# Transformer layer with windowed and differential attention, cross-attention and MLP

A Trainium2 kernel in Tile, and a series of changes to it. Each change is traced through the code, then its result is given.

The kernel runs one layer over 2048 tokens: normalised projections with rotary tables, differential and sliding-window attention, an output projection, cross-attention to a 256-row memory, and an MLP. TensorE mostly multiplies operands that `split` or `slab` cuts into a high and a low float32r part, accumulating in the eight PSUM banks tagged `s`, `t` and `o`; ScalarE and VectorE evacuate PSUM and, with GpSimd, scale and normalise. Phases hand data on through DRAM tiles such as `qk_d`, `v_d`, `ow_d`, `od_d` and `kv_d`, made from pool `dp`. SBUF tiles share slots by tag (`main` 36, `stage` 6, `out` 3), and a slot passes on when every accessor of the earlier tile is done. Waits are generated from the recorded reads and writes of each tile, DRAM tiles included, and `behind` adds issue-order edges for loads and transposes.

## The inputs

The reference program's inputs, by name, type and shape:

~~~text
x: float32 [1, 2048, 1024]
mem: float32 [1, 256, 1024]
positions: int32 [1, 2048]
g_mix: float32 [1, 1024]
w_in: float32 [1, 1024, 2304]
sinks: float32 [1, 8]
lambda_q1: float32 [1, 64]
lambda_k1: float32 [1, 64]
lambda_q2: float32 [1, 64]
lambda_k2: float32 [1, 64]
g_diff: float32 [1, 128]
w_out: float32 [1, 1024, 1024]
g_cross: float32 [1, 1024]
g_mem: float32 [1, 1024]
w_cq: float32 [1, 1024, 1024]
w_ckv: float32 [1, 1024, 2048]
w_co: float32 [1, 1024, 1024]
g_mlp: float32 [1, 1024]
w_up: float32 [1, 1024, 4096]
w_down: float32 [1, 4096, 1024]
g_final: float32 [1024]
~~~

## The kernel

This version passes the check below. Parts that the changes do not touch are left out, as marked.

~~~python
import math
from contextlib import ExitStack
import numpy as np
import concourse.bass as bass
import concourse.tile as tile
from concourse import mybir
from concourse.masks import make_identity
F32 = mybir.dt.float32
F32R = mybir.dt.float32r
BF16 = mybir.dt.bfloat16
I32 = mybir.dt.int32
AF = mybir.ActivationFunctionType
ALU = mybir.AluOpType
AX = mybir.AxisListType
P = 128
S = 2048
D = 1024
NT = S // P
DT = D // P
HD = 64
EPS = 1e-5
NEG = -3.0e38
MEM = 256
LAM_INIT = 0.8 - 0.6 * math.exp(-0.3 * 0)
MAGIC_ROUND = 12582912.0
TWO_PI = 2.0 * math.pi
# ... lines 27 to 31 left out
UP = (True, False, True, False)
CHUNKS = (3, 2, 1, 0)
POOL = ((1, 1), (3, 1))
WHOLE = (0, 2, 4, 6)
COLUMNS_PER_UNIT = 16 / 28
AHEAD, WOUT = 3, 28
MAIN, STAGE, SLAB, W2, WIN, W2O = 36, 6, 4, 8, 5, 3
BANKS = dict(s=4, t=2, o=2)
SPLIT = ((1, 0, 1, 0, 1, 0, 1, 0), (1, 1, 1, 0, 1, 1, 1, 0), (1, 0, 0, 1, 0, 0, 1, 0))
def f(t):
    return t.bitcast(F32)
def whole(j):
    return j // 2 in WHOLE
class K:
    def main(self, shape=(P, D), dtype=F32R, name="main"):
        return self.main_pool.tile(list(shape), dtype, name=name, tag="main", bufs=MAIN)
    def stage(self, shape=(P, D), dtype=F32, name="stage"):
        return self.stage_pool.tile(list(shape), dtype, name=name, tag="stage", bufs=STAGE)
    def w4(self, shape=(P, D), dtype=F32, name="w4"):
        return self.work_pool.tile(list(shape), dtype, name=name, tag="w4", bufs=SLAB)
    def w2(self, shape=(P, 512), dtype=F32, name="w2"):
        return self.work_pool.tile(list(shape), dtype, name=name, tag="w2", bufs=W2)
    def win(self, shape=(P, 512), dtype=F32, name="win"):
        return self.work_pool.tile(list(shape), dtype, name=name, tag="win", bufs=WIN)
    def w2o(self, shape=(P, 512), dtype=F32, name="w2o"):
        return self.work_pool.tile(list(shape), dtype, name=name, tag="out", bufs=W2O)
    def ps(self, tag, shape=(P, 512), name="ps"):
        return self.psum_pool.tile(list(shape), F32, name=name, tag=tag, bufs=BANKS[tag])
    def bank(self, i, name="ps"):
        return self.ps("ssssttoo"[i], name=name)
    def small(self, shape, name, dtype=F32, bufs=3):
        return self.tiny_pool.tile(list(shape), dtype, name=name, tag=name, bufs=bufs)
    def behind(self, inst, other):
        info = mybir.DependencyInfo(mybir.DependencyClass.NoSync, mybir.DependencyReason.DATA)
        self.tc.add_manual_dep(inst.ins, other.ins.name, info, reason="order")
    def load(self, dst, src, behind=None, chain="stage"):
        inst = self.nc.sync.dma_start(dst, src)
        for x in (self.last_load.get(chain), behind):
            if x is not None:
                self.behind(inst, x)
        self.last_load[chain] = inst
    def slab(self, src, hi=None, lo=None, eng="gpsimd", behind=None, chain="stage"):
        nc = self.nc
        wf = self.stage(name="wf")
        self.load(wf, src, behind, chain)
        if hi is None:
            hi, lo = self.w4(dtype=F32R, name="wh"), self.w4(dtype=F32R, name="wl")
        nc.scalar.copy(hi, wf)
        getattr(nc, eng).tensor_tensor(lo, wf, f(hi), op=ALU.subtract)
        return hi, lo
# ... lines 82 to 96 left out
    def split(self, hi, lo, src, scale=None):
        nc = self.nc
        if scale is None:
            nc.scalar.copy(hi, src)
            nc.vector.tensor_tensor(lo, src, f(hi), op=ALU.subtract)
        else:
            nc.scalar.activation(hi, src, AF.Copy, scale=scale)
            nc.vector.scalar_tensor_tensor(lo, src, scale, f(hi), op0=ALU.mult, op1=ALU.subtract)
    def rsqrt_mean(self, ss, n, out):
# ... lines 106 to 109 left out
        else:
            v, y, t = (self.tiny_pool.tile([p, w], F32, name=x, tag=f"{x}{w}", bufs=1) for x in ("rs_v", "rs_y", "rs_t"))
# ... lines 112 to 119 left out
    def square_into(self, total, x, first, eng="gpsimd"):
        nc = self.nc
        if first:
            nc.scalar.activation(total, x, AF.Square)
        else:
            sq = self.win(list(x.shape), name="sq")
            nc.scalar.activation(sq, x, AF.Square)
            getattr(nc, eng).tensor_tensor(total, total, sq, op=ALU.add)
    def token_rsqrt(self, totals, out):
        nc = self.nc
        n = out.shape[1]
        col = self.ps("o", [P, n], name="col")
        for i in range(n):
            for x, tot in enumerate(totals):
                nc.tensor.matmul(
                    col[:, i : i + 1], tot[:, P * i : P * i + P], self.ones, start=(x == 0), stop=(x == len(totals) - 1)
                )
        self.rsqrt_mean(col, D, out)
    def row_rsqrt(self, total, out):
        row = self.ps("o", name="row")
        self.nc.tensor.matmul(row, self.ones.broadcast_to([P, P]), total, start=True, stop=True)
        self.rsqrt_mean(row, D, out)
    def rows(self, cols, tag):
        n = cols.shape[1]
        row = self.ps(tag, [P, P * n], name="row")
        for i in range(n):
            self.nc.tensor.matmul(
                row[:, P * i : P * i + P], cols[:, i : i + 1].broadcast_to([P, P]), self.ident, start=True, stop=True
            )
        return row
def constants(k, pool):
    nc = k.nc
    k.ident = pool.tile([P, P], F32, name="ident")
    make_identity(nc, k.ident)
    k.identb = pool.tile([P, P], BF16, name="identb")
    nc.scalar.copy(k.identb, k.ident)
    k.gv = pool.tile([P, 48], F32, name="gv")
    k.load(k.gv, k.a["gvec"])
    k.g_mix, k.g_cross, k.g_mem, k.g_mlp, k.g_final = (k.gv[:, 8 * i : 8 * i + 8] for i in range(5))
    k.g_diff, k.inv_freq, k.sgn, k.qk_scale = (k.gv[:, 40 + i : 41 + i] for i in range(4))
def phase_in(k, pool):
    nc, tc, a = k.nc, k.tc, k.a
    with ExitStack() as es:
        wp = es.enter_context(tc.tile_pool(name="in_w", bufs=1, reuse_waits="tile"))
        small = lambda dt=F32R, name="a": wp.tile([P, 512], dt, name=name, tag="a", bufs=16)
        part = lambda name: wp.tile([P, 512], F32R, name=name, tag="b", bufs=3)
        ss = k.small([P, NT], "ss0", bufs=1)
        rstd = k.small([P, NT], "rstd0", bufs=1)
        wvh = [wp.tile([P, 640], F32R, name=f"wvh{d}", tag="a", bufs=16) for d in range(DT)]
        wvl = [wp.tile([P, 640], F32R, name=f"wvl{d}", tag="a", bufs=16) for d in range(DT)]
        hh, hl = [], []
        for c in range(4):
            hh.append([k.main([P, 2, 512], name="hh") for _ in range(4)])
            hl.append([k.main([P, 2, 512], name="hl") for _ in range(4)])
        hs = lambda h, c, d: h[c][d // 2][:, d % 2]
        def v_out(j, pv):
            r = rstd[:, j : j + 1]
            vs = k.small([P, P], "vs", bufs=2)
            w = P if whole(j) else 2 * P
            for n in range(2):
                nc.scalar.activation(vs[:, 64 * n : 64 * n + 64], pv[n][:, 0:64], AF.Copy, scale=r)
                dif = pv[n][:, 64:320]
                vr = part("vr")
                if whole(j):
                    nc.scalar.activation(f(vr)[:, :256], dif, AF.Copy, scale=r)
                else:
                    v4 = vr.rearrange("p (h x e) -> p h x e", h=2, x=2)
                    k.split(v4[:, :, 0], v4[:, :, 1], dif.rearrange("p (h e) -> p h e", h=2), r)
                nc.sync.dma_start(
                    k.v_d[2 * n : 2 * n + 2, :, j, :w].rearrange("h p e -> p h e"),
                    f(vr)[:, : 2 * w].rearrange("p (h e) -> p h e", h=2),
                )
            nc.sync.dma_start(k.vs_d[:, j, :], vs)
        for c in range(4):
            cs = slice(512 * c, 512 * c + 512)
            for d in range(0, DT, 2):
                xs = k.stage([P, 2, 512], name="xs")
                k.load(xs, a["xT"][d * P : d * P + 2 * P, cs].rearrange("(t p) n -> p t n", p=P))
                for y in range(2):
                    dd = d + y
                    if c == 0:
                        wv = k.stage([P, 640], name="wv")
                        k.load(wv, a["w_v"][dd * P : dd * P + P, :])
                    k.split(hs(hh, c, dd), hs(hl, c, dd), xs[:, y], k.g_mix[:, dd : dd + 1])
                    if c == 0:
# ... lines 205 to 229 left out
        def slab(n):
            wf = k.stage(name="wf")
            k.load(wf, a["w_qk"][n])
            hi, lo = [small(name="wh") for _ in range(2)], [small(name="wl") for _ in range(2)]
            for i in range(2):
                src = wf[:, 512 * i : 512 * i + 512]
                nc.scalar.copy(hi[i], src)
                nc.gpsimd.tensor_tensor(lo[i], src, f(hi[i]), op=ALU.subtract)
            return hi, lo
        def project(w, c, bank):
            pa = k.bank(bank, name="pa")
            for d in range(DT):
                for i, (s_, m_) in enumerate(((w[0], hh), (w[0], hl), (w[1], hh))):
                    nc.tensor.matmul(
                        pa,
                        s_[d // 4][:, P * (d % 4) : P * (d % 4) + P],
                        hs(m_, c, d),
                        start=(d == 0 and i == 0),
                        stop=(d == DT - 1 and i == 2),
                    )
            return pa
        def halves():
            t = k.main([P, 2, 512], F32, name="rot")
            return t[:, 0], t[:, 1]
        def spill(o, hi, scale, store):
            k.split(hi.bitcast(F32R), o.bitcast(F32R), o, scale)
            store((hi, o))
        order = (4, 5, 0, 1, 2, 3)
        w = slab(12)
        ahead = [slab(2 * order[0]), slab(2 * order[0] + 1)]
        tab = [k.stage([P, 2, 512], name="tab") for _ in range(4)]
        for c in range(4):
            for i in range(2):
                for j in range(4):
                    k.load(tab[c][32 * j : 32 * j + 32, i], k.cs_d[i, :, 512 * c : 512 * c + 512])
            pr = k.rows(rstd[:, 4 * c : 4 * c + 4], "t")
            for i in range(2):
                nc.vector.tensor_tensor(tab[c][:, i], pr, tab[c][:, i], op=ALU.mult)
        memory_norm(k, small)
        for c in range(4):
            cs = slice(512 * c, 512 * c + 512)
            cos, sin = tab[c][:, 0], tab[c][:, 1]
            pa = project(w, c, c)
            (m1, m2), (sw, hi) = halves(), halves()
            nc.vector.tensor_tensor(m1, pa, cos, op=ALU.mult)
            nc.vector.tensor_tensor(m2, pa, sin, op=ALU.mult)
            nc.sync.dma_start(sw[0:64, :], m2[64:128, :])
            nc.sync.dma_start(sw[64:128, :], m2[0:64, :])
            nc.vector.scalar_tensor_tensor(m1, sw, k.sgn, m1, op0=ALU.mult, op1=ALU.add)
            def store(t, cs=cs):
                for x in range(2):
                    for hf in range(2):
                        nc.sync.dma_start(k.qk_d[6][:, x, 32 * hf : 32 * hf + 32, cs], t[x][64 * hf : 64 * hf + 64])
            spill(m1, hi, 1.0, store)
        for x, n in enumerate(order):
            scale = k.qk_scale if n < 4 else HD**-0.5
            (wa, wb), ahead = ahead, []
            for c in range(4):
                if x + 1 < len(order) and c < 2:
                    ahead.append(slab(2 * order[x + 1] + c))
                cs = slice(512 * c, 512 * c + 512)
                cos, sin = tab[c][:, 0], tab[c][:, 1]
                pa, pb = project(wa, c, c), project(wb, c, 4 + c)
                (ac, bs), (as_, bc) = halves(), halves()
                nc.vector.tensor_tensor(ac, pa, cos, op=ALU.mult)
                nc.vector.tensor_tensor(as_, pa, sin, op=ALU.mult)
                nc.vector.tensor_tensor(bs, pb, sin, op=ALU.mult)
                nc.gpsimd.tensor_tensor(ac, ac, bs, op=ALU.subtract)
                nc.vector.tensor_tensor(bc, pb, cos, op=ALU.mult)
                nc.gpsimd.tensor_tensor(bc, bc, as_, op=ALU.add)
                for hf, (o, hi) in enumerate(((ac, bs), (bc, as_))):
                    def store(t, hf=hf, n=n, cs=cs):
                        for x in range(2):
                            nc.sync.dma_start(k.qk_d[n][:, x, 32 * hf : 32 * hf + 32, cs], t[x])
                    spill(o, hi, scale, store)
def rope_tables(k):
    nc, a = k.nc, k.a
    pi = k.stage([P, 512], I32, name="pi")
    for q in range(4):
        k.load(pi[32 * q : 32 * q + 32, :], a["positions"][:, 512 * q : 512 * q + 512].broadcast_to([32, 512]))
    an = k.stage([P, 512], F32, name="an")
    t = k.stage([P, 512], F32, name="rt")
    nc.vector.tensor_copy(an, pi)
    nc.vector.tensor_scalar(an, an, k.inv_freq, None, op0=ALU.mult)
    for m in (4096.0, 1.0):
        nc.vector.tensor_scalar(t, an, 1.0 / (m * TWO_PI), MAGIC_ROUND, op0=ALU.mult, op1=ALU.add)
        nc.vector.tensor_scalar(t, t, -MAGIC_ROUND, None, op0=ALU.add)
        for cc in (C1, C2, C3):
            nc.vector.scalar_tensor_tensor(an, t, -m * cc, an, op0=ALU.mult, op1=ALU.add)
    t2 = k.stage([P, 512], F32, name="rt2")
    nc.vector.scalar_tensor_tensor(t, an, -1.0, an, op0=ALU.mult, op1=ALU.max)
    nc.vector.tensor_scalar(t, t, -1.0, 0.5 * math.pi, op0=ALU.mult, op1=ALU.add)
    nc.scalar.activation(t2, t, AF.Sin)
    for q in range(4):
        nc.sync.dma_start(k.cs_d[0, :, 512 * q : 512 * q + 512], t2[32 * q : 32 * q + 32, :])
    for side, op in ((math.pi, ALU.min), (-math.pi, ALU.max)):
        nc.vector.tensor_scalar(t, an, -1.0, side, op0=ALU.mult, op1=ALU.add)
        nc.vector.tensor_tensor(an, an, t, op=op)
    nc.scalar.activation(t, an, AF.Sin)
    for q in range(4):
        nc.sync.dma_start(k.cs_d[1, :, 512 * q : 512 * q + 512], t[32 * q : 32 * q + 32, :])
def attention_constants(k, pool):
    nc, a = k.nc, k.a
    temp = k.stage(name="temp")
    mf, lam, pr = temp[:, :P], temp[:, P : 3 * P].rearrange("p (a b) -> p a b", b=HD), temp[:, 3 * P : 4 * P].rearrange("p (a b) -> p a b", b=HD)
    sm, ex = temp[:, 512:514], temp[:, 514:516]
    k.tri = pool.tile([P, P], BF16, name="tri")
# ... lines 337 to 341 left out
    above = pool.tile([P, 2, P], F32, name="above")
# ... lines 343 to 347 left out
    k.ones = pool.tile([P, 1], F32, name="ones")
    nc.gpsimd.memset(k.ones, 1.0)
    k.sink = pool.tile([P, 8], F32, name="sink")
    k.load(k.sink, a["sinks"].broadcast_to([P, 8]))
    k.nsink = pool.tile([P, 8], F32, name="nsink")
    nc.vector.tensor_scalar(k.nsink, k.sink, -1.0, None, op0=ALU.mult)
    k.load(temp[:, P : 3 * P], a["lambdas"].broadcast_to([P, 4 * HD]))
    nc.vector.tensor_tensor(pr, lam[:, 0:2, :], lam[:, 2:4, :], op=ALU.mult)
    nc.vector.tensor_reduce(sm, pr, axis=AX.X, op=ALU.add)
    nc.scalar.activation(ex, sm, AF.Exp)
    k.nlam = pool.tile([P, 1], F32, name="nlam")
    nc.vector.tensor_tensor(k.nlam, ex[:, 1:2], ex[:, 0:1], op=ALU.subtract)
    nc.vector.tensor_scalar(k.nlam, k.nlam, -LAM_INIT, None, op0=ALU.add)
def phase_attention(k, mt):
    nc = k.nc
    kv, sw, started, turned = {}, {}, {}, []
    def load_kv(h, j, behind):
        cs = slice(512 * j, 512 * j + 512)
        kt = k.main([P, 2, 512], name="kt")
        k.load(f(kt), k.qk_d[h][2:4, :, :, cs].rearrange("m x f t -> (x f) m t"), behind, "main")
        v = k.main(name="v")
        vp = []
        for i in range(2):
# ... lines 371 to 373 left out
            k.load(u, k.v_d[h, :, t : t + 2, :w], chain="main")
            vp.append(u if whole(t) else u.bitcast(F32R).rearrange("p t (x e) -> p t x e", x=2))
        kv[h, j] = kt, vp
    def softmax(i, h, s, res):
# ... lines 378 to 380 left out
        qs = slice(256 * s, 256 * s + 256)
        qv = k.qk_d[h][0:2, :, :, qs]
        q = k.main([P, 2, 2, 256], name="q")
        behind = started.get(i - AHEAD)
# ... lines 385 to 393 left out
        for j, w in enumerate(chunks):
            kt = kv[h, j][0]
            for t in range(2):
# ... lines 397 to 400 left out
                for c in range(2):
# ... lines 402 to 407 left out
                    if last:
                        nc.tensor.matmul(sc[:, u - P : u], k.identb, k.tri, start=False, stop=True)
                    nc.vector.tensor_reduce(nm[:, t, j, c : c + 1], sc[:, :u], axis=AX.X, op=ALU.max, negate=True)
                    nc.scalar.activation(
                        p[:, c, :u], sc[:, :u], AF.Exp, bias=nm[:, t, j, c : c + 1], accum_out=l[:, t, j, c : c + 1]
# ... lines 413 to 416 left out
                yield
        res.append((h, s, chunks, pt, nm, l))
    def weigh(h, s, chunks, pt, nm, l):
        nch = len(chunks)
# ... lines 421 to 423 left out
        if nch > 1:
            bm = k.small([P, 2, 1, 2], "bm")
            nc.vector.tensor_reduce(bm.rearrange(swap), nm.rearrange(swap), axis=AX.X, op=ALU.min)
            nc.vector.tensor_tensor(sc, bm.broadcast_to([P, 2, nch, 2]), nm, op=ALU.subtract)
            nc.scalar.activation(sc, sc, AF.Exp)
            nc.vector.tensor_tensor(l, l, sc, op=ALU.mult)
            nc.vector.tensor_reduce(r.rearrange(swap), l.rearrange(swap), axis=AX.X, op=ALU.add)
            nc.vector.reciprocal(r, r)
        else:
            nc.vector.reciprocal(r, l)
        nc.vector.tensor_scalar(r[:, :, :, 1], r[:, :, :, 1], k.nlam, None, op0=ALU.mult)
        if nch > 1:
            nc.vector.tensor_tensor(sc, sc, r.broadcast_to([P, 2, nch, 2]), op=ALU.mult)
        else:
            sc = r
        each = [(j, t, *pt[t, j]) for j in range(nch) for t in range(2)]
        for j, t, p, u in each:
            nc.gpsimd.tensor_tensor(p[:, 1, :u], p[:, 1, :u], sc[:, t, j, 1:2].broadcast_to([P, u]), op=ALU.mult)
            if (j, t) in POOL:
                nc.gpsimd.tensor_tensor(p[:, 0, :u], p[:, 0, :u], sc[:, t, j, 0:1].broadcast_to([P, u]), op=ALU.mult)
                nc.gpsimd.tensor_tensor(p[:, 0, :u], p[:, 0, :u], p[:, 1, :u], op=ALU.add)
        yield
# ... lines 446 to 451 left out
    def values(h, s, chunks, pt, nm, l):
        o = k.ps("o", name="o")
        nk = sum(chunks) // P
        def multiply(v, ms, first, last):
            if len(ms) == 2:
                passes = [(v[:, x, y], ms[m][:, x, :], 0) for x in range(2) for y, m in ((0, 0), (0, 1), (1, 0))]
            else:
                passes = [(v[:, 0], ms[0][:, 0, :], 0), (v[:, 1], ms[0][:, 1, : P if last else 2 * P], P * last)]
            for i, (a, b, lo) in enumerate(passes):
                nc.tensor.matmul(o[:, lo:256], a, b, start=(first and i == 0), stop=(last and i == len(passes) - 1))
        todo = None
        for kk in range(0, nk, 2):
            tt = k.ps("t", [P, 2, 256], name="tt")
            short = whole(kk) and kk == nk - 2
            for x in range(2):
                j, col = (kk + x) // 4, P * ((kk + x) % 4)
                for t in range(x if short else 0, 2):
                    n = 0 if short and x else P * t
                    tr = nc.tensor.transpose(tt[:, x, n : n + P], pt[t, j][0][:, 0, col : col + P], k.ident)
                    if kk == x == t == 0 and turned:
                        k.behind(tr, turned[-1])
                    turned.append(tr)
            if whole(kk):
                ms = [k.w2([P, 2, 256], name="af")]
# ... lines 476 to 478 left out
                ms = [k.w2([P, 2, 256], F32R, name=n) for n in ("ah", "al")]
                k.split(*ms, tt)
            if todo:
                multiply(*todo)
            todo = kv[h, kk // 4][1][kk % 4 // 2], ms, kk == 0, kk == nk - 2
            yield
        multiply(*todo)
        yield
        os_ = k.w2o([P, 2, 256], name="os")
        nc.scalar.copy(os_[:, 0], o[:, :256])
        nc.gpsimd.tensor_tensor(os_[:, 1], os_[:, 0], os_[:, 0], op=ALU.mult)
        cs = slice(256 * (s % 2), 256 * (s % 2) + 256)
        nc.sync.dma_start(k.od_d[s // 2][h, :, cs], os_[:, 0])
        pss = k.ps("t", [1, 256], name="pss")
        nc.tensor.matmul(pss, k.ones, os_[:, 1], start=True, stop=True)
        row = k.w2o([1, 256], name="row")
        nc.scalar.copy(row, pss)
        nc.sync.dma_start(k.ss_d[s // 2][h : h + 1, cs], row)
    def window_load(cc, g, behind):
        lo = 0 if cc else P
        q = k.stage([P, 4, 256], F32R, name="wq")
        k.load(f(q), k.qk_d[4 + g][:, :, :, 256 * cc : 256 * cc + 256].rearrange("m x f t -> (x f) m t"), behind)
        ks = k.stage([P, 2, 384], F32R, name="wk")
        for x in range(2):
            if lo:
                nc.gpsimd.memset(f(ks)[:, x, :P], 0.0)
            for half in range(2):
                k.load(
                    f(ks)[64 * half : 64 * half + 64, x, lo:], k.qk_d[6][g, x, :, 256 * cc - P + lo : 256 * cc + 256]
                )
        b0 = 1 if lo else 0
        v = k.small([P, 3, 64], "wv", bufs=2)
        k.load(v[:, b0:, :], k.vs_d[:, 2 * cc - 1 + b0 : 2 * cc + 2, 64 * g : 64 * g + 64])
        return q, ks, v
    def window_softmax(i, cc, g, b, res):
        if (cc, g) not in sw:
            sw[cc, g] = window_load(cc, g, started.get(i - AHEAD))
        q, ks, vs = sw[cc, g]
        blk = 2 * cc + b
        nm, l, e = (k.small([P, 4], n) for n in ("wnm", "wl", "we"))
        p = k.win([P, 4, P], name="wp")
        for jj in range(2):
            two = slice(2 * jj, 2 * jj + 2)
            sc = k.ps("s", [P, 2, 256], name="wsc")
            for j in range(2):
                for x in range(2):
                    nc.tensor.matmul(
# ... lines 526 to 528 left out
                        start=(x == 0),
                        stop=(x == 1 and blk > 0),
                    )
                if blk == 0:
                    nc.tensor.matmul(sc[:, j, P:], k.identb, k.tri, start=False, stop=True)
            sv = sc[:, :, P:]
            if blk:
                nc.vector.copy_predicated(sv, k.above, sc[:, :, :P])
            nc.vector.tensor_reduce(nm[:, two], sv, axis=AX.X, op=ALU.max, negate=True)
            nc.vector.tensor_tensor(nm[:, two], nm[:, two], k.nsink[:, 4 * g + 2 * jj : 4 * g + 2 * jj + 2], op=ALU.min)
            for j in range(2):
# ... lines 540 to 545 left out
        nc.vector.reciprocal(l, l)
        nc.gpsimd.tensor_tensor(p, p, l.unsqueeze(2).broadcast_to([P, 4, P]), op=ALU.mult)
        res.append((cc, g, b, p))
        yield
    def window_values(cc, g, b, p):
        vs = sw[cc, g][2]
        blk = 2 * cc + b
        tt = k.ps("t", [P, 4, P], name="wtt")
        for j in range(4):
            nc.tensor.transpose(tt[:, j, :], p[:, j], k.ident)
        a1 = k.win([P, 4, P], name="wa1")
        nc.scalar.copy(a1, tt)
        parts = [(b + 1, a1)]
        if blk:
            a0 = k.win([P, 4, P], name="wa0")
            nc.gpsimd.affine_select(
# ... lines 562 to 564 left out
                out=a1, in_=a1, compare_op=ALU.is_ge, fill=0.0, base=0, pattern=[[0, 4], [1, P]], channel_multiplier=-1
            )
            parts = [(b, a0), (b + 1, a1)]
        yield
        o = k.ps("o", [64, 512], name="wo")
        for x, (i, t) in enumerate(parts):
            nc.tensor.matmul(
                o, vs[:, i, :], t.rearrange("p a b -> p (a b)"), start=(x == 0), stop=(x == len(parts) - 1)
            )
        os_ = k.w2o([64, 4, P], name="wos")
        nc.scalar.copy(os_.rearrange("p a b -> p (a b)"), o)
        cs = slice(P * (blk % 4), P * (blk % 4) + P)
        nc.sync.dma_start(k.ow_d[blk // 4][:, 64 * g : 64 * g + 64, cs].rearrange("t f k -> f t k"), os_)
        yield
    units = [(h, s) for h in range(4) for s in (range(8) if UP[h] else range(7, -1, -1))]
    wins = [(cc, g, b) for cc in range(7, -1, -1) for g in range(2) for b in (1, 0)]
    steps = []
    def at(times, make, *args):
        state = []
        def step():
            if not state:
                state.append(make(*(y for x in args for y in (x[0] if isinstance(x, list) else (x,)))))
            return next(state[0], None)
        steps.extend((t, len(steps) + n, step) for n, t in enumerate(times))
    start = 0.0
# ... lines 590 to 592 left out
        def scores(h, s, i=i, res=res):
            yield from softmax(i, h, s, res)
# ... lines 595 to 603 left out
        def window_scores(cc, g, b, i=i, res=res):
            yield from window_softmax(i, cc, g, b, res)
        at([each * (i + x) for x in WS], window_scores, *win)
        at([each * (i + 1 + x) for x in WV] + [each * (i + 1 + WV[-1])], window_values, res)
    def column(n, i):
        memory_column(k, mt, n, started.get(int(i) - AHEAD))
        yield
    for n in range(16):
        at([each * n / COLUMNS_PER_UNIT], column, n, n / COLUMNS_PER_UNIT)
    for _, _, step in sorted(steps, key=lambda x: x[:2]):
        step()
    return started
def memory_norm(k, half):
# ... lines 617 to 628 left out
    for y in range(2):
# ... lines 630 to 636 left out
        for x in range(2):
            nc.sync.dma_start(k.mt_d[x][y], f(mt[x]))
def memory_load(k):
    mt = [[k.main([P, 4, MEM], name="mt") for _ in range(2)] for _ in range(2)]
    for y in range(2):
        for x in range(2):
            k.load(f(mt[x][y]), k.mt_d[x][y], chain="main")
    return mt
def memory_column(k, mt, n, behind):
    nc = k.nc
    w = k.slab(k.a["w_ckv"][n], behind=behind, chain="fill")
    pk = k.ps("t", [P, MEM], name="pk")
    for d in range(DT):
        for z, (s_, m_) in enumerate(((0, 0), (0, 1), (1, 0))):
            nc.tensor.matmul(
                pk, w[s_][:, P * d : P * d + P], mt[m_][d // 4][:, d % 4], start=(d == 0 and z == 0), stop=(d == DT - 1 and z == 2)
            )
    t = k.w2o([P, 2, MEM], F32R, name="kv")
    k.split(t[:, 0], t[:, 1], pk)
    for x in range(2):
        nc.sync.dma_start(k.kv_d[x][n // 4][:, n % 4], f(t)[:, x])
def phase_out(k, after):
    nc, a = k.nc, k.a
    wo = [
        k.slab(a["w_out"][i * P : i * P + P, :], k.main(name="woh"), k.main(name="wol"), "vector" if i % 2 else "gpsimd", after)
        for i in range(8)
    ]
    gd = k.small([P, 1], "gd", bufs=1)
    nc.vector.tensor_scalar(gd, k.g_diff, 1.0 - LAM_INIT, None, op0=ALU.mult)
    for c in CHUNKS:
        ss, rs = k.small([64, 32], "dss", bufs=2), k.small([64, 32], "drs", bufs=2)
        k.load(ss, k.ss_d[c].rearrange("h (a b) -> (h a) b", b=32))
        k.rsqrt_mean(ss, 128, rs)
        nc.sync.dma_start(k.rs_d[c].rearrange("o h (a b) -> (o h a) b", b=32), rs)
        o = [k.main([P, 2, 512], F32, name="o") for _ in range(4)]
        rb = [k.main([P, 2, 512], F32, name="rb") for _ in range(2)]
        oh, ol = [k.main([P, 2, 512], name="oh") for _ in range(4)], [k.main([P, 2, 512], name="ol") for _ in range(4)]
        for i in range(4):
            y = i % 2
            src = (k.ow_d, k.od_d)[i // 2][c][2 * y : 2 * y + 2]
            k.load(o[i], src.rearrange("t p k -> p t k"), chain="main")
            if i < 2:
                k.split(oh[i], ol[i], o[i])
            else:
                k.load(rb[y], k.rs_d[c][:, 2 * y : 2 * y + 2, :].broadcast_to([P, 2, 512]), chain="main")
                nc.gpsimd.tensor_tensor(o[i], o[i], rb[y], op=ALU.mult)
                k.split(oh[i], ol[i], o[i], gd)
        tot = k.w2o(name="tot")
        for y in range(4):
            x = k.stage([P, 2, 512], name="x")
            k.load(x, a["xT"][2 * P * y : 2 * P * y + 2 * P, 512 * c : 512 * c + 512].rearrange("(t p) n -> p t n", p=P))
            for i in range(2):
                n = 2 * y + i
                po = k.ps("s", name="po")
                for d in range(8):
                    for z, (s_, m_) in enumerate(((0, oh), (1, oh), (0, ol))):
                        nc.tensor.matmul(
                            po, wo[d][s_][:, P * n : P * n + P], m_[d // 2][:, d % 2], start=(d == 0 and z == 0), stop=(d == 7 and z == 2)
                        )
                nc.vector.tensor_tensor(x[:, i], po, x[:, i], op=ALU.add)
                k.square_into(tot, x[:, i], n == 0)
            nc.sync.dma_start(k.x1_d[c][2 * y : 2 * y + 2].rearrange("t p n -> p t n"), x)
        k.token_rsqrt([tot], k.rs1[:, 4 * c : 4 * c + 4])
def cross_queries(k):
    nc, a = k.nc, k.a
    kk = [[k.main([P, 4, MEM], name="kk") for _ in range(2)] for _ in range(2)]
    for i in range(2):
        for x in range(2):
            k.load(f(kk[i][x]), k.kv_d[x][i], chain="main")
    wq = [[k.main(name="wq") for _ in range(2)] for _ in range(DT)]
    for h in range(4):
# ... lines 708 to 720 left out
def cross_scores(k, wq):
    nc = k.nc
    r16 = k.rs1
    def load(g, c, half):
        cs = slice(256 * half, 256 * half + 256)
        hi, lo = [], []
        for y in range(2):
            x = k.stage([P, 4, 256], name="x")
            k.load(x, k.x1_d[c][4 * y : 4 * y + 4, :, cs].rearrange("t p n -> p t n"))
            if g % 2:
                for i in range(2):
                    h_, l_ = (k.w2([P, 2, 256], F32R, name=n) for n in ("xh", "xl"))
                    k.split(h_, l_, x[:, 2 * i : 2 * i + 2])
                    hi += [h_[:, 0], h_[:, 1]]
                    lo += [l_[:, 0], l_[:, 1]]
            else:
                h_, l_ = (k.w4([P, 4, 256], F32R, name=n) for n in ("xh", "xl"))
                k.split(h_, l_, x)
                hi += [h_[:, i] for i in range(4)]
                lo += [l_[:, i] for i in range(4)]
        return hi, lo
    def scores(x, t, mid):
        sc = [k.ps("s", name="sc") for _ in range(2)]
        ts = slice(P * t, P * t + P)
        for d in range(DT):
            for z, (s_, m_) in enumerate(((0, 0), (0, 1), (1, 0))):
                for n in range(2):
                    nc.tensor.matmul(
                        sc[n], x[s_][d][:, ts], wq[d][m_][:, 512 * n : 512 * n + 512], start=(d == 0 and z == 0), stop=(d == DT - 1 and z == 2)
                    )
            if d == 3:
                mid()
        return sc
    def softmax(j, sc):
# ... lines 755 to 757 left out
        for n in range(2):
            two = slice(2 * n, 2 * n + 2)
            s2 = sc[n].rearrange("p (a b) -> p a b", a=2)
            nc.vector.tensor_reduce(nm[:, two], s2, axis=AX.X, op=ALU.max, negate=True)
            nc.vector.tensor_scalar(nm[:, two], nm[:, two], r, None, op0=ALU.mult)
            p.append(k.win([P, 2, 256], name="p"))
            for i in range(2):
                h = 2 * n + i
                nc.scalar.activation(p[n][:, i], s2[:, i], AF.Exp, bias=nm[:, h : h + 1], scale=r, accum_out=l[:, h : h + 1])
            nc.vector.reciprocal(l[:, two], l[:, two])
            nc.gpsimd.tensor_tensor(p[n], p[n], l[:, two].unsqueeze(2).broadcast_to([P, 2, 256]), op=ALU.mult)
        return p
    def turn(t, p, out):
        for n in range(2):
            pt = k.ps("t", [P, 4, P], name="pt")
            for i in range(4):
                nc.tensor.transpose(pt[:, i], p[n][:, i // 2, P * (i % 2) : P * (i % 2) + P], k.ident)
            for i in range(2):
                nc.scalar.copy(out[2 * n + i][:, :, P * t : P * t + P], pt[:, 2 * i : 2 * i + 2])
    res = {}
    todo = []
    last = lambda: turn(*todo.pop(0)) if todo else None
    for g in range(8):
        c, half = CHUNKS[g // 2], g % 2
        if half == 0:
            cs = slice(4 * c, 4 * c + 4)
            nc.vector.tensor_scalar(r16[:, cs], k.rs1[:, cs], 1.0 / 16.0, None, op0=ALU.mult)
            res[c] = [k.main([P, 2, 512], F32, name="pT") for _ in range(4)]
# ... lines 786 to 826 left out
    def rstd(tot, i):
        if i % 2 == 0:
            rb[i // 2] = k.main([P, 2, 512], F32, name="rb")
        k.row_rsqrt(tot, rb[i // 2][:, i % 2])
# ... lines 831 to 870 left out
def mlp_tokens(k, half, c):
    xt = []
    for y in range(4):
        x = k.stage([P, 2, 512], name="xs")
        k.load(x, k.x2_d[CHUNKS[2 * half + c]][2 * y : 2 * y + 2].rearrange("t p n -> p t n"))
        hi, lo = k.main([P, 2, 512], name="xh"), k.main([P, 2, 512], name="xl")
        for i in range(2):
            d = 2 * y + i
            k.split(hi[:, i], lo[:, i], x[:, i], k.g_mlp[:, d : d + 1])
            xt.append((hi[:, i], lo[:, i]))
    return xt
def phase_mlp(k, xt, rb, last_rstd):
    nc, a = k.nc, k.a
    FC = 16
# ... lines 885 to 897 left out
    def out_piece(o, ch, y, lo, w):
        dst = k.out[2 * P * y : 2 * P * y + 2 * P, 512 * ch + lo : 512 * ch + lo + w]
        nc.sync.dma_start(dst.rearrange("(t p) n -> p t n", p=P), o)
    def finish(acc, ch, c, lo, w, last):
# ... lines 902 to 917 left out
        for y in range(4):
            o = k.stage([P, 2, w], name="o")
            for i in range(2):
# ... lines 921 to 924 left out
                else:
                    nc.vector.scalar_tensor_tensor(o[:, i], av, g, row, op0=ALU.mult, op1=ALU.mult)
            out_piece(o, ch, y, lo, w)
        yield
    def lower(acc, u, w, half, fc, c, ns=range(DT)):
        last = fc == FC - 1
        for lo, wd in ((0, 256), (256, 256)) if last and half and c else ((0, 512),):
# ... lines 932 to 943 left out
            if last:
                ends.append(finish(acc, CHUNKS[2 * half + c], c, lo, wd, lo > 0))
            if last and half and c:
                tail(lo > 0)
    def load_acc(acc, half, c):
        for y in range(4):
            acc[y, c] = k.main([P, 2, 512], F32, name="acc")
            k.load(acc[y, c], k.x2_d[CHUNKS[2 * half + c]][2 * y : 2 * y + 2].rearrange("t p n -> p t n"), chain="main")
    ends = []
    def end(i):
        if ends:
            next(ends[i])
    def tail(last):
        for i in (2, 2, 1, 2) if last else (1,):
            end(i)
    prev = None
    for half in range(2):
        acc, nx = {}, []
        for fc in range(FC):
# ... lines 963 to 987 left out
            else:
                if half == 0:
                    nx.append(mlp_tokens(k, 1, 0))
                lower(*prev, 1, range(4))
                lower(acc, u, wd, half, fc, 0)
                upper(u, wu, xt[1], rb[half], 1, k.w2)
                end(0)
                if half == 0:
                    nx.append(mlp_tokens(k, 1, 1))
                lower(*prev, 1, range(4, DT))
                end(0)
# ... lines 999 to 1001 left out
def build(nc, tc, a, out):
# ... lines 1003 to 1005 left out
    with ExitStack() as es:
        dp = es.enter_context(tc.tile_pool(name="dram", bufs=1, space=bass.MemoryType.DRAM))
        dram = lambda name, *shape: dp.tile(list(shape), F32, name=name)
        k.qk_d = [dram(f"qk_d{n}", 4 if n < 6 else 2, 2, HD, S) for n in range(7)]
        k.v_d = dram("v_d", 4, P, NT, 2 * P)
        k.vs_d = dram("vs_d", P, NT, P)
        k.cs_d = dram("cs_d", 2, 32, S)
        k.ow_d, k.od_d = ([dram(f"{n}{i}", 4, P, 512) for i in range(4)] for n in ("ow_d", "od_d"))
        k.ss_d = [dram(f"ss_d{i}", 4, 512) for i in range(4)]
        k.rs_d = [dram(f"rs_d{i}", 1, 4, 512) for i in range(4)]
        k.kv_d = [[dram(f"kv_d{x}{i}", P, 4, MEM) for i in range(4)] for x in range(2)]
        k.mt_d = [[dram(f"mt_d{x}{i}", P, 4, MEM) for i in range(2)] for x in range(2)]
        k.x1_d, k.x2_d = ([dram(f"{n}{c}", DT, P, 512) for c in range(4)] for n in ("x1_d", "x2_d"))
        pool = lambda name, **kw: es.enter_context(tc.tile_pool(name=name, bufs=1, reuse_waits="tile", **kw))
# ... lines 1020 to 1025 left out
        k.rs1 = cp.tile([P, NT], F32, name="rs1")
# ... lines 1027 to 1032 left out
        xt = []
        rb, last_rstd = cross_mix(k, pt, vw, lambda: xt.extend(mlp_tokens(k, 0, c) for c in range(2)))
        phase_mlp(k, xt, rb, last_rstd)
def arrange(x, mem, positions, g_mix, w_in, sinks, lambda_q1, lambda_k1, lambda_q2, lambda_k2,
            g_diff, w_out, g_cross, g_mem, w_cq, w_ckv, w_co, g_mlp, w_up, w_down, g_final):
    A = lambda v: np.asarray(v)
    c = np.ascontiguousarray
    x, w_in = A(x)[0], A(w_in)[0]
    gvec = np.zeros((P, 48), np.float32)
    for i, g in enumerate((g_mix, g_cross, g_mem, g_mlp, g_final)):
        gvec[:, 8 * i : 8 * i + 8] = A(g).reshape(DT, P).T
    gvec[:, 40] = A(g_diff)[0]
    gvec[:, 41] = np.tile(inv_freq(), 4)
    gvec[:, 42] = np.repeat(np.asarray([-1.0, 1.0], np.float32), 64)
    gvec[:, 43] = np.repeat(np.asarray([HD**-0.5, 1.0], np.float32), 64)
    w_out = A(w_out)[0]
    rows = [np.concatenate([64 * t + np.arange(64), 64 * (t + 4) + np.arange(64)]) for t in range(4)]
    w_out = w_out[np.concatenate(rows + [np.arange(512, D)])]
    slabs = lambda w: c(w.reshape(DT, P, -1, P).transpose(2, 1, 0, 3).reshape(-1, P, D))
    cols = []
    half = np.arange(32)
    base_qd, base_kd = 768, 1280
    for h in range(4):
        maps = [base_qd + h * 128, base_qd + h * 128 + 64, base_kd + h * 128, base_kd + h * 128 + 64]
        for hf in range(2):
            cols.append(np.concatenate([m + 32 * hf + half for m in maps]))
    for g in range(2):
        for hf in range(2):
            cols.append(np.concatenate([(4 * g + j) * 64 + 32 * hf + half for j in range(4)]))
    cols.append(np.concatenate([512 + 64 * j + 32 * hf + half for hf in range(2) for j in range(2)]))
    w_qk = np.stack([w_in[:, cc].reshape(DT, P, P).transpose(1, 0, 2).reshape(P, D) for cc in cols])
    cuts = [(640, 704), (1792, 2048), (704, 768), (2048, 2304)]
    w_v = np.concatenate([w_in[:, i:j] for i, j in cuts], axis=1)
    return {
        "x": c(x),
        "xT": c(x.T),
        "positions": c(A(positions)),
        "gvec": gvec,
        "w_qk": c(w_qk),
        "w_v": c(w_v),
        "mem": c(A(mem)[0]),
        "w_out": c(w_out),
# ... lines 1075 to 1079 left out
        "sinks": c(A(sinks)),
        "lambdas": c(np.concatenate([A(v) for v in (lambda_q1, lambda_q2, lambda_k1, lambda_k2)], axis=1)),
    }
def inv_freq():
    return (10000.0 ** (-np.arange(0, HD, 2) / HD)).astype(np.float32)
def launch(inputs):
    import concourse.bacc as bacc
    nc = bacc.Bacc("TRN2", target_bir_lowering=False, num_devices=1, dynamic_dma_scratch_size=512)
    arrays = arrange(**inputs)
    aps = {
        n: nc.dram_tensor(n, v.shape, mybir.dt.from_np(v.dtype), kind="ExternalInput").ap() for n, v in arrays.items()
    }
    out = nc.dram_tensor("out", (D, S), F32, kind="ExternalOutput").ap()
    with tile.TileContext(nc, schedule_with_timeline_sim=True) as tc:
        build(nc, tc, aps, out)
    return nc, arrays
def kernel(**inputs):
    from concourse.bass_utils import run_bass_kernel_spmd
    nc, arrays = launch(inputs)
    r = run_bass_kernel_spmd(nc, [arrays], core_ids=[0])
    return np.ascontiguousarray(r.results[0]["out"].T).reshape(1, S, D)
~~~

## The check

Each version is built for the chip and then run in the instruction-level simulator with its race detector on. The run must end, and the outputs must be finite and agree with the reference within bounds. A version can fail by a data race (a PSUM bank conflict among them), a semaphore race, a deadlock, NaN or inf, wrong values, a read of memory that it has not written, or a refusal by the build. The simulator fills memory that was never written with NaN and refuses most reads of bytes that still belong to an earlier tile. Tile gives a tile its slot at its first write; tiles of one tag take their slots in the order in which the code first writes them, while other ready work may be reordered; a deadlock over slots is found when the kernel is built.

## Change 1, to the kernel above

~~~diff
--- before.py
+++ after.py
@@ -260,8 +260,7 @@
         tab = [k.stage([P, 2, 512], name="tab") for _ in range(4)]
         for c in range(4):
             for i in range(2):
-                for j in range(4):
-                    k.load(tab[c][32 * j : 32 * j + 32, i], k.cs_d[i, :, 512 * c : 512 * c + 512])
+                k.load(tab[c][:, i], k.cs_d[i, :, 512 * c : 512 * c + 512].unsqueeze(1).broadcast_to([32, 4, 512]))
             pr = k.rows(rstd[:, 4 * c : 4 * c + 4], "t")
             for i in range(2):
                 nc.vector.tensor_tensor(tab[c][:, i], pr, tab[c][:, i], op=ALU.mult)
@@ -273,13 +272,13 @@
             (m1, m2), (sw, hi) = halves(), halves()
             nc.vector.tensor_tensor(m1, pa, cos, op=ALU.mult)
             nc.vector.tensor_tensor(m2, pa, sin, op=ALU.mult)
-            nc.sync.dma_start(sw[0:64, :], m2[64:128, :])
-            nc.sync.dma_start(sw[64:128, :], m2[0:64, :])
+            for i in range(4):
+                nc.sync.dma_start(sw[i::4, :], m2[(i + 2) % 4 :: 4, :])
             nc.vector.scalar_tensor_tensor(m1, sw, k.sgn, m1, op0=ALU.mult, op1=ALU.add)
             def store(t, cs=cs):
                 for x in range(2):
-                    for hf in range(2):
-                        nc.sync.dma_start(k.qk_d[6][:, x, 32 * hf : 32 * hf + 32, cs], t[x][64 * hf : 64 * hf + 64])
+                    for i in range(4):
+                        nc.sync.dma_start(k.qk_d[6][i % 2, x, 32 * (i // 2) : 32 * (i // 2) + 32, cs], t[x][i::4])
             spill(m1, hi, 1.0, store)
         for x, n in enumerate(order):
             scale = k.qk_scale if n < 4 else HD**-0.5
@@ -300,7 +299,7 @@
                 for hf, (o, hi) in enumerate(((ac, bs), (bc, as_))):
                     def store(t, hf=hf, n=n, cs=cs):
                         for x in range(2):
-                            nc.sync.dma_start(k.qk_d[n][:, x, 32 * hf : 32 * hf + 32, cs], t[x])
+                            nc.sync.dma_start(k.qk_d[n][:, x, 32 * hf : 32 * hf + 32, cs].rearrange("m f t -> f m t"), t[x])
                     spill(o, hi, scale, store)
 def rope_tables(k):
     nc, a = k.nc, k.a
@@ -1043,23 +1042,24 @@
         gvec[:, 8 * i : 8 * i + 8] = A(g).reshape(DT, P).T
     gvec[:, 40] = A(g_diff)[0]
     gvec[:, 41] = np.tile(inv_freq(), 4)
-    gvec[:, 42] = np.repeat(np.asarray([-1.0, 1.0], np.float32), 64)
-    gvec[:, 43] = np.repeat(np.asarray([HD**-0.5, 1.0], np.float32), 64)
+    gvec[:, 42] = np.tile(np.repeat(np.asarray([-1.0, 1.0], np.float32), 2), 32)
+    gvec[:, 43] = np.tile(np.repeat(np.asarray([HD**-0.5, 1.0], np.float32), 2), 32)
     w_out = A(w_out)[0]
     rows = [np.concatenate([64 * t + np.arange(64), 64 * (t + 4) + np.arange(64)]) for t in range(4)]
     w_out = w_out[np.concatenate(rows + [np.arange(512, D)])]
     slabs = lambda w: c(w.reshape(DT, P, -1, P).transpose(2, 1, 0, 3).reshape(-1, P, D))
     cols = []
     half = np.arange(32)
+    turns = lambda parts: np.stack(parts, axis=1).ravel()
     base_qd, base_kd = 768, 1280
     for h in range(4):
         maps = [base_qd + h * 128, base_qd + h * 128 + 64, base_kd + h * 128, base_kd + h * 128 + 64]
         for hf in range(2):
-            cols.append(np.concatenate([m + 32 * hf + half for m in maps]))
+            cols.append(turns([m + 32 * hf + half for m in maps]))
     for g in range(2):
         for hf in range(2):
-            cols.append(np.concatenate([(4 * g + j) * 64 + 32 * hf + half for j in range(4)]))
-    cols.append(np.concatenate([512 + 64 * j + 32 * hf + half for hf in range(2) for j in range(2)]))
+            cols.append(turns([(4 * g + j) * 64 + 32 * hf + half for j in range(4)]))
+    cols.append(turns([512 + 64 * j + 32 * hf + half for hf in range(2) for j in range(2)]))
     w_qk = np.stack([w_in[:, cc].reshape(DT, P, P).transpose(1, 0, 2).reshape(P, D) for cc in cols])
     cuts = [(640, 704), (1792, 2048), (704, 768), (2048, 2304)]
     w_v = np.concatenate([w_in[:, i:j] for i, j in cuts], axis=1)
~~~

The change interleaves the four 32-row groups of each `w_qk` column block across partitions and rewrites the `tab` loads, the `sw` swap, the `qk_d` stores and `gvec` columns 42 and 43 accordingly. Two things are to be checked: whether every partition of `tab[c]`, `k.sgn` and `k.qk_scale` matches the row it multiplies, and whether the stores put each row at its former place in `qk_d`.

`turns` stacks four 32-element vectors on axis 1 and ravels them, so group m, frequency f lies on partition 4f + m. The new load reads `k.cs_d` as [32, 4, 512], each frequency row four times running, which puts frequency f on partitions 4f to 4f + 3 of `tab[c][:, i]`. The Trainium skill, page "DMA: Bandwidth & Descriptors", allows a DMA source to repeat. In slab 12, m = 2·hf + j. `m2[(i + 2) % 4 :: 4, :]` is the other half of the same head and frequency, and column 42 repeats -1, -1, 1, 1: minus on half 0, plus on half 1. Column 43 repeats 1/8, 1/8, 1, 1: query maps 0 and 1 scaled, key maps not. Each factor meets its row.

For `qk_d[6]`, `t[x][i::4]` is the 32 rows of group i, sent to head `i % 2` and features from `32 * (i // 2)`. For the other blocks, `rearrange("m f t -> f m t")` walks the destination with f outside m, pairing partition 4f + m with map m, feature 32·hf + f. Every row reaches its former place.

Verdict: it passes the check.

Result: the version passed the check.

## Change 2, to the kernel above

~~~diff
--- before.py
+++ after.py
@@ -185,11 +185,11 @@
                 else:
                     v4 = vr.rearrange("p (h x e) -> p h x e", h=2, x=2)
                     k.split(v4[:, :, 0], v4[:, :, 1], dif.rearrange("p (h e) -> p h e", h=2), r)
-                nc.sync.dma_start(
+                nc.scalar.dma_start(
                     k.v_d[2 * n : 2 * n + 2, :, j, :w].rearrange("h p e -> p h e"),
                     f(vr)[:, : 2 * w].rearrange("p (h e) -> p h e", h=2),
                 )
-            nc.sync.dma_start(k.vs_d[:, j, :], vs)
+            nc.scalar.dma_start(k.vs_d[:, j, :], vs)
         for c in range(4):
             cs = slice(512 * c, 512 * c + 512)
             for d in range(0, DT, 2):
@@ -279,7 +279,7 @@
             def store(t, cs=cs):
                 for x in range(2):
                     for hf in range(2):
-                        nc.sync.dma_start(k.qk_d[6][:, x, 32 * hf : 32 * hf + 32, cs], t[x][64 * hf : 64 * hf + 64])
+                        nc.scalar.dma_start(k.qk_d[6][:, x, 32 * hf : 32 * hf + 32, cs], t[x][64 * hf : 64 * hf + 64])
             spill(m1, hi, 1.0, store)
         for x, n in enumerate(order):
             scale = k.qk_scale if n < 4 else HD**-0.5
@@ -300,7 +300,7 @@
                 for hf, (o, hi) in enumerate(((ac, bs), (bc, as_))):
                     def store(t, hf=hf, n=n, cs=cs):
                         for x in range(2):
-                            nc.sync.dma_start(k.qk_d[n][:, x, 32 * hf : 32 * hf + 32, cs], t[x])
+                            nc.scalar.dma_start(k.qk_d[n][:, x, 32 * hf : 32 * hf + 32, cs], t[x])
                     spill(o, hi, scale, store)
 def rope_tables(k):
     nc, a = k.nc, k.a
@@ -488,12 +488,12 @@
         nc.scalar.copy(os_[:, 0], o[:, :256])
         nc.gpsimd.tensor_tensor(os_[:, 1], os_[:, 0], os_[:, 0], op=ALU.mult)
         cs = slice(256 * (s % 2), 256 * (s % 2) + 256)
-        nc.sync.dma_start(k.od_d[s // 2][h, :, cs], os_[:, 0])
+        nc.scalar.dma_start(k.od_d[s // 2][h, :, cs], os_[:, 0])
         pss = k.ps("t", [1, 256], name="pss")
         nc.tensor.matmul(pss, k.ones, os_[:, 1], start=True, stop=True)
         row = k.w2o([1, 256], name="row")
         nc.scalar.copy(row, pss)
-        nc.sync.dma_start(k.ss_d[s // 2][h : h + 1, cs], row)
+        nc.scalar.dma_start(k.ss_d[s // 2][h : h + 1, cs], row)
     def window_load(cc, g, behind):
         lo = 0 if cc else P
         q = k.stage([P, 4, 256], F32R, name="wq")
@@ -574,7 +574,7 @@
         os_ = k.w2o([64, 4, P], name="wos")
         nc.scalar.copy(os_.rearrange("p a b -> p (a b)"), o)
         cs = slice(P * (blk % 4), P * (blk % 4) + P)
-        nc.sync.dma_start(k.ow_d[blk // 4][:, 64 * g : 64 * g + 64, cs].rearrange("t f k -> f t k"), os_)
+        nc.scalar.dma_start(k.ow_d[blk // 4][:, 64 * g : 64 * g + 64, cs].rearrange("t f k -> f t k"), os_)
         yield
     units = [(h, s) for h in range(4) for s in (range(8) if UP[h] else range(7, -1, -1))]
     wins = [(cc, g, b) for cc in range(7, -1, -1) for g in range(2) for b in (1, 0)]
@@ -654,7 +654,7 @@
     t = k.w2o([P, 2, MEM], F32R, name="kv")
     k.split(t[:, 0], t[:, 1], pk)
     for x in range(2):
-        nc.sync.dma_start(k.kv_d[x][n // 4][:, n % 4], f(t)[:, x])
+        nc.scalar.dma_start(k.kv_d[x][n // 4][:, n % 4], f(t)[:, x])
 def phase_out(k, after):
     nc, a = k.nc, k.a
     wo = [
~~~

The change issues the stores into `v_d`, `vs_d`, `qk_d`, `od_d`, `ss_d`, `ow_d` and `kv_d` from `nc.scalar` instead of `nc.sync`. Two things are to be checked: whether each later load of these DRAM tiles on `nc.sync` still waits for the stores it reads, and whether the stores' waits in ScalarE's queue leave the slots of `main`, `out` and `b` obtainable without a cycle.

All seven destinations are tiles of the pool `dp`, so their reads and writes are recorded. In `load_kv`, `kt` reads maps 2:4 of one 512-column chunk, which four stores wrote (two `hf`, two `x`). In `phase_out`, `ss` reads 4 × 512 values of `ss_d[c]`, which eight stores of 1 × 256 wrote. `kk[i][x]` reads a `kv_d` tile filled by four columns n. Each load on `nc.sync` waits for the completion of the stores it overlaps, whichever queue issued them.

A store waits for the writers of its source: for `qk_d` the two instructions of `split`, for `row` the line `nc.scalar.copy(row, pss)`. `hh` and `hl` hold 32 of 36 `main` slots, so `halves`, at two tiles a trip, waits for the stores of two trips earlier. With three slots in `b`, the fourth `vr` waits for the first one's store; in `out`, every accessor of `os_` stands before the first write of `row`. Each of these waits points to an earlier statement, so no store stands in ScalarE's queue before an instruction it needs, and no cycle closes.

Verdict: it passes the check.

Result: the version passed the check.

## Change 3, on top of change 2

~~~diff
--- before.py
+++ after.py
@@ -185,11 +185,11 @@
                 else:
                     v4 = vr.rearrange("p (h x e) -> p h x e", h=2, x=2)
                     k.split(v4[:, :, 0], v4[:, :, 1], dif.rearrange("p (h e) -> p h e", h=2), r)
-                nc.scalar.dma_start(
+                nc.sync.dma_start(
                     k.v_d[2 * n : 2 * n + 2, :, j, :w].rearrange("h p e -> p h e"),
                     f(vr)[:, : 2 * w].rearrange("p (h e) -> p h e", h=2),
                 )
-            nc.scalar.dma_start(k.vs_d[:, j, :], vs)
+            nc.sync.dma_start(k.vs_d[:, j, :], vs)
         for c in range(4):
             cs = slice(512 * c, 512 * c + 512)
             for d in range(0, DT, 2):
@@ -488,7 +488,7 @@
         nc.scalar.copy(os_[:, 0], o[:, :256])
         nc.gpsimd.tensor_tensor(os_[:, 1], os_[:, 0], os_[:, 0], op=ALU.mult)
         cs = slice(256 * (s % 2), 256 * (s % 2) + 256)
-        nc.scalar.dma_start(k.od_d[s // 2][h, :, cs], os_[:, 0])
+        nc.sync.dma_start(k.od_d[s // 2][h, :, cs], os_[:, 0])
         pss = k.ps("t", [1, 256], name="pss")
         nc.tensor.matmul(pss, k.ones, os_[:, 1], start=True, stop=True)
         row = k.w2o([1, 256], name="row")
@@ -654,7 +654,7 @@
     t = k.w2o([P, 2, MEM], F32R, name="kv")
     k.split(t[:, 0], t[:, 1], pk)
     for x in range(2):
-        nc.scalar.dma_start(k.kv_d[x][n // 4][:, n % 4], f(t)[:, x])
+        nc.sync.dma_start(k.kv_d[x][n // 4][:, n % 4], f(t)[:, x])
 def phase_out(k, after):
     nc, a = k.nc, k.a
     wo = [
~~~

The change moves the stores into `v_d`, `vs_d`, `od_d` and `kv_d` back to `nc.sync`, leaving those into `qk_d`, `ss_d` and `ow_d` on `nc.scalar`. Two things are to be checked: whether loads of `od_d` and `ss_d`, now written from different queues, wait for every store, and whether the tag `out` slots, shared by tiles stored from both queues, are reused only after their stores complete.

For each c, `od_d[c]` receives eight stores of 128 × 256 on `nc.sync`, four `h` times two values of `s`, and `ss_d[c]` eight stores of 1 × 256 on `nc.scalar`. `k.load(ss, ...)` reads all 4 × 512 values and so overlaps eight stores; `k.load(o[i], ...)` for i of 2 or 3 reads two heads and overlaps four. Both tiles come from `dp`, so each overlap becomes a wait on that store's completion. The two loads depend on different tiles, and neither relies on the relative position of the two queues.

Tag `out` has three slots. `os_` is read by the GpSimd square, the `nc.sync` store and the `pss` matmul; `row` and `wos` by one `nc.scalar` store each; `t` in `memory_column` by the VectorE subtraction of `split` and two `nc.sync` stores. A slot passes on after all accessors of its tile, so the new writer waits on whichever queue holds the last one. Every accessor of `os_` stands before the first write of `row`, and those of the tiles before them stand earlier still. Reuse follows completion.

Verdict: it passes the check.

Result: the version passed the check.

## Change 4, on top of change 1

~~~diff
--- before.py
+++ after.py
@@ -1042,8 +1042,8 @@
         gvec[:, 8 * i : 8 * i + 8] = A(g).reshape(DT, P).T
     gvec[:, 40] = A(g_diff)[0]
     gvec[:, 41] = np.tile(inv_freq(), 4)
-    gvec[:, 42] = np.tile(np.repeat(np.asarray([-1.0, 1.0], np.float32), 2), 32)
-    gvec[:, 43] = np.tile(np.repeat(np.asarray([HD**-0.5, 1.0], np.float32), 2), 32)
+    gvec[:, 42] = np.repeat(np.asarray([-1.0, 1.0], np.float32), 64)
+    gvec[:, 43] = np.repeat(np.asarray([HD**-0.5, 1.0], np.float32), 64)
     w_out = A(w_out)[0]
     rows = [np.concatenate([64 * t + np.arange(64), 64 * (t + 4) + np.arange(64)]) for t in range(4)]
     w_out = w_out[np.concatenate(rows + [np.arange(512, D)])]
~~~

The change sets `gvec` columns 42 and 43 to two runs of 64 equal values instead of a pattern that repeats every four partitions. Two things are to be checked: whether `k.sgn` has on each partition the sign that the row of `sw` there needs, and whether `k.qk_scale` has on each partition the factor for the query or key row that `turns` places there.

In the version it starts from, `turns` places row f of group m on partition 4f + m. For slab 12, m = 2·hf + j, and `sw` holds the other half on the same partition. The line `nc.vector.scalar_tensor_tensor(m1, sw, k.sgn, m1, op0=ALU.mult, op1=ALU.add)` therefore needs -1 where hf is 0 and +1 where hf is 1, a sign that changes every two partitions. The new column 42 is -1 on partitions 0 to 63, that is f below 16, and +1 on the rest. Half 1 is wrong for f below 16 and half 0 for f from 16 on: 64 of 128 key rows are rotated with the wrong sign.

Column 43 is the second fault, met in the later loop for `n < 4`. Partitions 4f and 4f + 1 hold queries, 4f + 2 and 4f + 3 keys. Now all four get 1/8 for f below 16 and 1 above, so query-key products carry 1/64 or 1 where 1/8 is due.

All stores still write finite values to their places; both attentions then weigh tokens by wrong scores, and the output is wrong.

Verdict: it gives wrong values.

Result: the version gave wrong values.

~~~text
output 0 (1, 2048, 1024): relative error 1.266e+00 (under 2e-2 is asked for); farthest at (0, 158, 823): 34.15116500854492 for -22.62360191345215
~~~

## Change 5, to the kernel above

~~~diff
--- before.py
+++ after.py
@@ -279,7 +279,7 @@
             def store(t, cs=cs):
                 for x in range(2):
                     for hf in range(2):
-                        nc.sync.dma_start(k.qk_d[6][:, x, 32 * hf : 32 * hf + 32, cs], t[x][64 * hf : 64 * hf + 64])
+                        nc.scalar.dma_start(k.qk_d[6][:, x, 32 * hf : 32 * hf + 32, cs], t[x][64 * hf : 64 * hf + 64])
             spill(m1, hi, 1.0, store)
         for x, n in enumerate(order):
             scale = k.qk_scale if n < 4 else HD**-0.5
~~~

The change issues the stores into `qk_d[6]` from `nc.scalar` instead of `nc.sync`. Two things are to be checked: whether the loads of `qk_d[6]` in `window_load` wait for all stores of the rows they read, and whether the `main` slots of `m1` and `hi` are reused only after the stores that read them complete.

`qk_d[6]` is a tile of pool `dp`. For each 512-column chunk and each x, two stores on `nc.scalar` write it, one per `hf`, each covering both heads and 32 features. A load in `window_load` reads one head, one x, all 64 features and up to 384 columns ending at 256·cc + 256. For odd `cc` and for 0 the columns lie in one chunk and overlap two stores; for `cc` of 2, 4 or 6 they cross a chunk border and overlap four. Each overlap gives the load on `nc.sync` a wait for that store's completion, so all rows are present.

`m1` shares a `main` tile with `m2`, and `hi` one with `sw`. `spill` stores `hi` as x = 0 and `m1` as x = 1, two DMAs from each tile. `hh` and `hl` occupy 32 of 36 slots, so trip c + 2 takes slots of trip c, and its first writes wait until every accessor of those tiles, the `nc.scalar` stores included, has completed. Those stores need only the `split` of trip c, which precedes them; nothing waits in a ring.

Verdict: it passes the check.

Result: the version passed the check.

## Change 6, on top of change 5

~~~diff
--- before.py
+++ after.py
@@ -278,8 +278,8 @@
             nc.vector.scalar_tensor_tensor(m1, sw, k.sgn, m1, op0=ALU.mult, op1=ALU.add)
             def store(t, cs=cs):
                 for x in range(2):
-                    for hf in range(2):
-                        nc.scalar.dma_start(k.qk_d[6][:, x, 32 * hf : 32 * hf + 32, cs], t[x][64 * hf : 64 * hf + 64])
+                    for i in range(4):
+                        nc.sync.dma_start(k.qk_d[6][i % 2, x, 32 * (i // 2) : 32 * (i // 2) + 32, cs], t[x][i::4])
             spill(m1, hi, 1.0, store)
         for x, n in enumerate(order):
             scale = k.qk_scale if n < 4 else HD**-0.5
~~~

The change replaces the two 64-partition stores per part into `qk_d[6]` with four stores of every fourth partition, issued from `nc.sync`. Two things are to be checked: whether partitions `t[x][i::4]` hold the rows of head `i % 2` and half `i // 2` under the column order in `arrange`, and whether the four stores together write every element of `qk_d[6]` that `window_load` reads.

In `arrange`, the last block is `np.concatenate([512 + 64 * j + 32 * hf + half for hf in range(2) for j in range(2)])`, so head j, half hf, frequency f lies on partition 64·hf + 32·j + f. `t[x][i::4]` selects partitions 4r + i for r from 0 to 31, and the store writes them as head `i % 2`, feature 32·(i // 2) + r. For i = 0 and r = 8 that is partition 32, head 1, half 0, frequency 0, written as head 0, feature 8. Each store takes eight rows from each of the four groups. A row lands right only where 4r + i = 32i + r, which holds for partitions 0 and 127 alone; 126 of 128 rows are misplaced.

The four stores do cover two heads, two halves of 32 features and every column, so `window_load` reads no unwritten element.

`q` comes from `qk_d[4 + g]`, whose features keep their order, while `ks` takes permuted features, partly of the other head. `window_softmax` then forms finite but wrong scores, and through `ow_d` they reach the output.

Verdict: it gives wrong values.

Result: the version gave wrong values.

~~~text
output 0 (1, 2048, 1024): relative error 1.168e+00 (under 2e-2 is asked for); farthest at (0, 351, 888): -24.86784553527832 for 35.63637161254883
~~~

## Change 7, on top of change 2

~~~diff
--- before.py
+++ after.py
@@ -279,7 +279,7 @@
             def store(t, cs=cs):
                 for x in range(2):
                     for hf in range(2):
-                        nc.scalar.dma_start(k.qk_d[6][:, x, 32 * hf : 32 * hf + 32, cs], t[x][64 * hf : 64 * hf + 64])
+                        nc.sync.dma_start(k.qk_d[6][:, x, 32 * hf : 32 * hf + 32, cs], t[x][64 * hf : 64 * hf + 64])
             spill(m1, hi, 1.0, store)
         for x, n in enumerate(order):
             scale = k.qk_scale if n < 4 else HD**-0.5
@@ -300,7 +300,7 @@
                 for hf, (o, hi) in enumerate(((ac, bs), (bc, as_))):
                     def store(t, hf=hf, n=n, cs=cs):
                         for x in range(2):
-                            nc.scalar.dma_start(k.qk_d[n][:, x, 32 * hf : 32 * hf + 32, cs], t[x])
+                            nc.sync.dma_start(k.qk_d[n][:, x, 32 * hf : 32 * hf + 32, cs], t[x])
                     spill(o, hi, scale, store)
 def rope_tables(k):
     nc, a = k.nc, k.a
~~~

The change moves the stores into `qk_d[6]` and `qk_d[n]` back to `nc.sync`, leaving those into `v_d`, `vs_d`, `od_d`, `ss_d`, `ow_d` and `kv_d` on `nc.scalar`. Two things are to be checked: whether the loads of `qk_d` in `load_kv`, `softmax` and `window_load` wait for the stores, and whether the `main` slots that `halves` takes are freed without a cycle through the `nc.sync` queue.

For each n, chunk and pair (`hf`, `x`), one store on `nc.sync` writes 32 features of all four maps into `qk_d[n]`. `kt` in `load_kv` reads two maps, both x and all 64 features of a chunk, so it overlaps four stores. `qv` in `softmax` and `wq` in `window_load` span 256 columns inside one chunk, also four. The key loads of `window_load` overlap two or four stores of `qk_d[6]`. These are `dp` tiles, so every overlap becomes a wait for completion; standing behind the stores on one queue is not what orders the loads.

`hh` and `hl` leave at most four `main` slots, and each trip takes two, so trip c + 2 waits for trip c's four stores, which wait for its `split`. The same queue carries the `wf` loads of `slab`. Such a load waits for a `stage` slot freed by the accessors of an earlier tile, such as an earlier slab's copies and subtractions; those wait for tag `a` slots freed by earlier readers, such as the matmuls of earlier units. None of these needs a store that comes later in the code. All of these edges run backwards, and no cycle forms.

Verdict: it passes the check.

Result: the version passed the check.

## Change 8, on top of change 3

~~~diff
--- before.py
+++ after.py
@@ -279,7 +279,7 @@
             def store(t, cs=cs):
                 for x in range(2):
                     for hf in range(2):
-                        nc.scalar.dma_start(k.qk_d[6][:, x, 32 * hf : 32 * hf + 32, cs], t[x][64 * hf : 64 * hf + 64])
+                        nc.sync.dma_start(k.qk_d[6][:, x, 32 * hf : 32 * hf + 32, cs], t[x][64 * hf : 64 * hf + 64])
             spill(m1, hi, 1.0, store)
         for x, n in enumerate(order):
             scale = k.qk_scale if n < 4 else HD**-0.5
@@ -574,7 +574,7 @@
         os_ = k.w2o([64, 4, P], name="wos")
         nc.scalar.copy(os_.rearrange("p a b -> p (a b)"), o)
         cs = slice(P * (blk % 4), P * (blk % 4) + P)
-        nc.scalar.dma_start(k.ow_d[blk // 4][:, 64 * g : 64 * g + 64, cs].rearrange("t f k -> f t k"), os_)
+        nc.sync.dma_start(k.ow_d[blk // 4][:, 64 * g : 64 * g + 64, cs].rearrange("t f k -> f t k"), os_)
         yield
     units = [(h, s) for h in range(4) for s in (range(8) if UP[h] else range(7, -1, -1))]
     wins = [(cc, g, b) for cc in range(7, -1, -1) for g in range(2) for b in (1, 0)]
~~~

The change moves the stores into `qk_d[6]` and `ow_d` back to `nc.sync`, leaving those into `qk_d[n]` and `ss_d` on `nc.scalar`. Two things are to be checked: whether `main` slots from `halves`, stored from `nc.sync` in one loop and `nc.scalar` in the next, are reused only after their stores complete, and whether the loads of `ow_d` and `ss_d` in `phase_out` wait for the stores.

`halves` makes eight tiles in the first loop and 6 × 4 × 2 = 48 in the second, while `hh` and `hl` hold 32 of the 36 `main` slots until the last unit. With four slots, trip c = 0 of the first unit takes those of the earlier loop's c = 2, and c = 2 takes those of that unit's c = 0. In the first loop each tile is read by two `nc.sync` stores, `hi` as x = 0 and `m1` as x = 1; `m2` is also read by the two swaps into `sw`. In the second, `ac` with `bs`, and `bc` with `as_`, are each read by two `nc.scalar` stores. A slot's next first write waits for all accessors of its old tile, so each handover waits on the queue that held the store.

`ow_d[c]` is filled by eight `nc.sync` stores of 64 × 4 × 128, all overlapped by each load of two t. `ss_d[c]` is filled by eight `nc.scalar` stores of 1 × 256, all overlapped by `k.load(ss, ...)`. Both are `dp` tiles, so each load waits for eight completions.

Verdict: it passes the check.

Result: the version passed the check.
